# A change to a kernel

A Trainium2 kernel in raw Bass. Each change is traced through the code before it is run; then its result is given, and at the end why.

## The inputs

From the reference program:

~~~python
D_MODEL = 1024
BATCH = 1
SEQ = 256
DEPTH = 2
N_MIXERS = 2
NORM_EPS = 1e-6
GDN_K_HEADS = 8
GDN_V_HEADS = 16
GDN_HEAD_K = 128
GDN_HEAD_V = 128
GDN_CONV = 4
GDN_CHUNK = 64
GDN_QK = GDN_K_HEADS * GDN_HEAD_K
GDN_V = GDN_V_HEADS * GDN_HEAD_V
GDN_CONV_DIM = 2 * GDN_QK + GDN_V
GDN_PROJ = GDN_CONV_DIM + GDN_V + 2 * GDN_V_HEADS
SC_WIDTH = 2 * D_MODEL
SC_CONV = 3
SC_PROJ = 4 * SC_WIDTH
N_GDN_LAYERS = (DEPTH + 1) // 2
N_SC_LAYERS = DEPTH // 2
DEPTH_2 = 1
RET_HEADS = D_MODEL // 256
RET_QK_DIM = D_MODEL
RET_V_DIM = 2 * D_MODEL
RET_HEAD_QK = RET_QK_DIM // RET_HEADS
RET_HEAD_V = RET_V_DIM // RET_HEADS
RET_CHUNK = 128
ROPE_BASE = 10000.0
GN_EPS = 1e-5
CONV_DIM = D_MODEL
CONV_WIDTH = 31
LN_EPS = 1e-5
RMS_EPS = 1e-6
IN_SPLITS = (RET_QK_DIM, RET_QK_DIM, RET_V_DIM, RET_V_DIM, CONV_DIM, CONV_DIM, CONV_DIM, D_MODEL, D_MODEL)
IN_WIDTH = sum(IN_SPLITS)
_drawn_inputs = setup_inputs
def setup_inputs(seed=0):
    out = dict(first_inputs(seed))
    for name, value in second_inputs(seed + 1).items():
        if name != "x":
            out[name + "_2"] = value
    return out
def setup_inputs(seed=0):
    import zlib
    import numpy as np
    out = dict(_drawn_inputs(seed))
    spreads = {}
    factors = {'b_ada_2': 4.65,
     'pre_norm_g_2': 8.0,
     'conv_b_2': 23.637,
     'conv_ln_g_2': 8.0,
     'conv_ln_b_2': 42.948,
     'post_norm_g_2': 8.0}
    for name, (base, spread) in spreads.items():
        noise = np.random.default_rng([zlib.crc32(name.encode()), seed]).standard_normal(out[name].shape)
        drawn = base * np.exp(spread * noise) if base else spread * noise
        out[name] = __import__('jax').numpy.asarray(drawn.astype(out[name].dtype))
    for name, factor in factors.items():
        out[name] = (out[name] * factor).astype(out[name].dtype)
    return out
~~~

## The kernel

This version passes the check below. Parts that the changes do not touch are left out, as marked.

~~~python
import math
from contextlib import ExitStack
import numpy as np
import concourse.bass as bass
from concourse import mybir
F32 = mybir.dt.float32
F32R = mybir.dt.float32r
I32 = mybir.dt.int32
ACT = mybir.ActivationFunctionType
ALU = mybir.AluOpType
AX_X = mybir.AxisListType.X
P = 128
SEQ = 256
NT = SEQ // P
D = 1024
KT = D // P
KH2 = KT // 2
ROPE_BASE = 10000.0
RMS_EPS = 1e-6
NORM_EPS = 1e-5
VH, KH = 16, 8
# ... lines 22 to 28 left out
CW = 31
# ... lines 30 to 43 left out
CC = 256
RING = 4
PHASES = [("qkv", 16), ("z", 8), ("gdn_out", 8), ("sc_in", 32), ("sc_out", 8), ("glu", 8), ("qk", 8), ("v", 8),
# ... lines 47 to 50 left out
CW2 = 2 * CC
# ... lines 52 to 54 left out
COUNT = dict(PHASES)
# ... lines 56 to 60 left out
ADA = 3
# ... lines 62 to 80 left out
def build(nc, x_in, pre_norm_w, post_norm_w, gdn_w_in, gdn_conv_w, gdn_A_log, gdn_dt_bias, gdn_norm_w, gdn_w_out,
# ... lines 82 to 84 left out
    with ctx:
        def sem(name):
            return ctx.enter_context(nc.semaphore(name))
# ... lines 88 to 102 left out
        K = 1024
        o_raw = top[0]
        raw = [new(f"w_raw{s}", [P, KT, CC]) for s in range(RING)]
        w_hi = [new(f"w_hi{s}", [P, KH2, CC], F32R) for s in range(4)]
        w_lo = [new(f"w_lo{s}", [P, KH2, CC], F32R) for s in range(4)]
# ... lines 108 to 110 left out
        hT_hi, hT_lo = hT[:, :, 0, :], hT[:, :, 1, :]
# ... lines 112 to 115 left out
        ident, ones = const[:, C_ID, :], const[:, C_ONE, :]
# ... lines 117 to 120 left out
        bg = new("bg", [P, SEQ])
# ... lines 122 to 124 left out
        wdec = new("wdec", [P, VH])
        lnss, rk, epsq, lnr = (at(n, o_ada + 6 * K + 64 * s, [P, NT, KH]) for s, n in enumerate(("lnss", "rk", "epsq", "lnr")))
        ngk, nb = (at(n, o_ada + 6 * K + 256 + 128 * s, [P, NT, VH]) for s, n in enumerate(("ngk", "nb")))
        acols = new("acols", [P, 4])
        mod = new("mod", [P, 3 * KT])
        gain1, gain2 = new("gain1", [P, 2 * KT]), new("gain2", [P, KT])
        eps_r, eps_n = new("eps_r", [P, 1]), new("eps_n", [P, 1])
        warm = new("warm", [P, 3])
        ss, ms, part, rstd, yss = new("ss", [P, 4]), new("ms", [P, 4]), new("part", [P, 4]), new("rstd", [P, 4]), new("yss", [P, NT, D // CW2])
# ... lines 134 to 136 left out
        xn = at("xn", o_ar, [P, NT, D])
        hx = at("hx", o_ar + 8 * K, [P, KT, SEQ])
        junk = at("junk", o_ar + 8 * K, [P, NT, D])
        vecs = at("vecs", o_ada + 4 * K, [P, 4, P])
# ... lines 141 to 144 left out
        PT = at("PT", o_ar + 48 * K, [P, NT, VH, P])
# ... lines 146 to 151 left out
        LT = at("LT", o_yT, [P, NT, VH, P])
# ... lines 153 to 157 left out
        S = [qkvT[:, 0:VH, 0:P], S1[:, :, :]]
# ... lines 159 to 186 left out
        glu, rp1, rp2 = (at(n, o_t + 2 * s * K, [P, 2, SEQ]) for s, n in enumerate(("glu", "rp1", "rp2")))
        lnm = at("lnm", o_t + 7 * K, [P, 2, SEQ])
# ... lines 189 to 200 left out
        psum = ctx.enter_context(nc.psum_tensor("psum", [P, 8, 512], F32))
        def bank(b, inner=SEQ):
            return psum[:, b, :].rearrange("p (a n) -> p a n", n=inner)
        raw_ready = [sem(f"raw_ready{s}") for s in range(RING)]
        hi_ready, lo_ready = sem("hi_ready"), sem("lo_ready")
        half_done = sem("half_done")
        bank_free = sem("bank_free")
        ada_ready = [sem(f"ada_ready{s}") for s in range(ADA)]
        ada_used = sem("ada_used")
        x_loaded = [sem(f"x_loaded{t}") for t in range(NT)]
        vecs_loaded, small_loaded, ba_loaded, rope_loaded = (
            sem(n) for n in ("vecs_loaded", "small_loaded", "ba_loaded", "rope_loaded"))
        row_loaded, decay_loaded, cleared, padded = (
            sem(n) for n in ("row_loaded", "decay_loaded", "cleared", "padded"))
        small_turned, small_ready = sem("small_turned"), sem("small_ready")
        pre_ss, pre_rstd, xn_ready = sem("pre_ss"), sem("pre_rstd"), sem("xn_ready")
        turned, hx_ready, hhi_ready, h_ready = (
            sem(n) for n in ("turned", "hx_ready", "hhi_ready", "h_ready"))
        y_ready, post_rstd = sem("y_ready"), sem("post_rstd")
# ... lines 220 to 227 stand in the diff
        nbT_ready, blocks_out, turned_out, solve_loaded = (
            sem(n) for n in ("nbT_ready", "blocks_out", "turned_out", "solve_loaded"))
        tap0, tap_step, qkv_ready = sem("tap0"), sem("tap_step"), sem("qkv_ready")
# ... lines 231 to 233 left out
        bg_turned, bgt_ready, eg_ready = sem("bg_turned"), sem("bgt_ready"), sem("eg_ready")
        sq_ready, l2_sum, epsq_ready = sem("sq_ready"), sem("l2_sum"), sem("epsq_ready")
        v_turned, vb_ready, k_turned, ktok_ready = (
# ... lines 237 to 245 stand in the diff
        w6_done, z6_ready, s6_done, s6_ready = (
            sem(n) for n in ("w6_done", "z6_ready", "s6_done", "s6_ready"))
        kdec_ready, u_done, u_ready, o0_done, s1_done, s1_ready = (
# ... lines 249 to 256 left out
        mod_done, mod_ready, gain2_ready = sem("mod_done"), sem("mod_ready"), sem("gain2_ready")
# ... lines 258 to 264 left out
        cv_step, mean_done, xc_ready, a2_ready, var_done, ln_step = (
            sem(n) for n in ("cv_step", "mean_done", "xc_ready", "a2_ready", "var_done", "ln_step"))
# ... lines 267 to 274 stand in the diff
        step_b = BS * P + BS
        step_h = NB * step_b
        l_dram = nc.dram_tensor("l_scratch", (NT * VH * step_h,), F32, kind="Internal").ap()
# ... lines 278 to 280 left out
        g_dram = nc.dram_tensor("g_scratch", (VH, SEQ), F32, kind="Internal").ap()
# ... lines 282 to 298 left out
        def _(sp):
# ... lines 300 to 303 left out
            def chunk(g, slot, src, wait=True):
                if wait:
                    sp.wait_ge(lo_ready, g * 2 - 2 * (RING - 1))
                o = raw[slot][:, :, :] if src.shape[-1] == CC else wide(raw[slot])
                sp.dma_start(o, src).then_inc(raw_ready[slot], 16)
            def phase(name, where, with_ada=False, start=0, of=cols):
                g0 = FIRST[name]
                def step(i):
                    for j in range(4):
                        w, r0, c = where(i, j)
                        g = i * 4 + (g0 + j)
                        chunk(g, j, of(w, r0, c))
                        if with_ada and j < ADA:
                            if not isinstance(i, int):
                                sp.wait_ge(ada_used, i * ADA + (j + 1))
                            sp.dma_start(ada[j][:, :], w_ada_2[0][bass.ds(i * P, P), j * D:(j + 1) * D]).then_inc(ada_ready[j], 16)
                if with_ada:
                    step(0)
                    start = 1
                if COUNT[name] // 4 - start > 1:
                    with sp.Fori(start, COUNT[name] // 4) as i:
                        step(i)
                else:
# ... lines 327 to 337 stand in the diff
            sp.dma_start(vecs[:, 0, :], gdn_conv_w[0].rearrange("j (n p) -> (j n) p", p=P)).then_inc(taps_loaded, 16)
            sp.dma_start(raw[0][:, KH2:KT, :], qkv_cols(0)[:, KH2:KT, :]).then_inc(raw_ready[0], 16)
            chunk(1, 1, qkv_cols(1), wait=False)
            chunk(2, 2, qkv_cols(2), wait=False)
            ba0 = GQKV + GV
            sp.wait_ge(padded, 1)
            sp.dma_start(ba_raw[:, :, 0:VH], cols(gdn_w_in[0], 0, ba0, VH)).then_inc(ba_loaded, 16)
            sp.dma_start(ba_raw[:, :, G_ROW:G_ROW + VH], cols(gdn_w_in[0], 0, ba0 + VH, VH)).then_inc(ba_loaded, 16)
            chunk(3, 3, qkv_cols(3), wait=False)
            for at_row, v in ((V_PRE2, pre_norm_g_2), (V_BADA, b_ada_2), (V_CB, conv_b_2),
                              (V_LG, conv_ln_g_2), (V_LB, conv_ln_b_2), (V_C, c_2)):
                n = v.shape[0] * v.shape[1] // P
                sp.dma_start(vecs[at_row:at_row + n, 1, :], v.rearrange("l (k p) -> (l k) p", p=P)).then_inc(vecs_loaded, 16)
            sp.dma_start(vecs[V_SC:P, 1, :], sc_conv_w[0].rearrange("j (n p) -> (j n) p", p=P)).then_inc(vecs_loaded, 16)
            sp.dma_start(vecs[:, 2, :], conv_w_2[0, 0:16].rearrange("j (n p) -> (j n) p", p=P)).then_inc(vecs_loaded, 16)
            sp.dma_start(vecs[0:120, 3, :], conv_w_2[0, 16:CW].rearrange("j (n p) -> (j n) p", p=P)).then_inc(vecs_loaded, 16)
            sp.dma_start(acols[G_ROW:G_ROW + VH, 0:1], gdn_A_log.rearrange("l h -> h l")).then_inc(small_loaded, 16)
# ... lines 355 to 445 left out
        def _(pe):
            def product(o, l_hi, l_lo, r_hi, r_lo, start, stop):
# ... lines 448 to 454 stand in the diff
                    s = j % 2 * 2 + h
                    pe.wait_ge(lo_ready, i * 8 + (2 * (g0 + j) + h + 1))
                    for m in range(2):
# ... lines 458 to 470 stand in the diff
                    pe.wait_ge(lo_ready, i * 8 + (2 * (g0 + j) + h + 1))
                    for m in range(2):
# ... lines 473 to 480 stand in the diff
            def wide_piece(g, h, m, b, a_hi, a_lo, k, start, stop):
                s, mine = g % 2 * 2 + h, slice(m * P, (m + 1) * P)
                for e in range(2):
                    ka = k + 2 * h + e
                    mm = product(psum[:, b + m, :], a_hi[:, ka, mine], a_lo[:, ka, mine], wide(w_hi[s])[:, e, :], wide(w_lo[s])[:, e, :],
                                 start and h == 0 and e == 0, stop and h == 1 and e == 1)
                return mm
            def wide_half(g, h, b, a_hi, a_lo, k, start, stop, operand=None):
                if operand is not None:
                    pe.wait_ge(operand[0], operand[1] + k // 2 + h + 1)
                pe.wait_ge(lo_ready, 2 * g + h + 1)
                for m in range(NT):
                    mm = wide_piece(g, h, m, b, a_hi, a_lo, k, start, stop)
                mm.then_inc(half_done, 1)
# ... lines 495 to 506 left out
            def wide_phase(name, a_hi, a_lo, operand=None, beside=None, upto=None):
                g0 = FIRST[name]
                for c in range(upto or COUNT[name]):
# ... lines 510 to 512 left out
                    elif c % 2 == 0:
                        pe.wait_ge(bank_free, g + 2)
# ... lines 515 to 519 left out
            def wide_deep(name, a_hi, a_lo, operand, start=0, beside=None):
                g0 = FIRST[name]
                for c in range(start, COUNT[name]):
                    if c % 4 == 0:
                        pe.wait_ge(bank_free, g0 + c // 2 + 2)
                    if c == COUNT[name] - 1 and beside is None:
                        wide_last(g0 + c, c // 4 * 2, a_hi, a_lo, c % 4 * KH2)
                        return
                    for h in range(2):
# ... lines 529 to 548 stand in the diff
            def keep_clock(times):
                for _ in range(times):
                    pe.matmul(bank(1, P)[:, 0:C_LOW + 1, :], ident, const[:, 0:C_LOW + 1, :], start=True, stop=True)
            def pre_norm(n, fill=(0, 0)):
                for t in range(NT):
                    keep_clock(fill[t])
                    for k in range(KT):
                        if k % KH2 == 0:
                            pe.wait_ge(xn_ready, (NT * n + t) * 2 + k // KH2 + 1)
# ... lines 558 to 563 stand in the diff
            pre_norm(0)
            pe.wait_ge(taps_loaded, 16)
            pe.transpose(psum[:, 3, 0:P], vecs[:, 0, :], ident).then_inc(small_turned, 1)
            def squares(n):
                pe.wait_ge(sq_ready, n + 1)
                for m in range(2):
# ... lines 570 to 587 left out
            def beside_qkv(c):
# ... lines 589 to 595 left out
                if c == 3:
# ... lines 597 to 600 left out
                    mm.then_inc(small_turned, 1)
                if c == 5:
                    pe.wait_ge(g_ready, NT)
                    for t in range(NT):
                        mm = pe.transpose(bank(6, P)[:, t, :], bg[:, t * P:(t + 1) * P], ident)
                    mm.then_inc(bg_turned, 1)
                    pe.matmul(psum[:, 6, SEQ:SEQ + VH], bg[:, P - 1:P].to_broadcast([P, P]), ident[:, G_ROW:G_ROW + VH], start=True,
                              stop=True).then_inc(bg_turned, 1)
                for n in KEYS.get(c, ()):
                    keys_by_queries(n // NT, n % NT)
# ... lines 611 to 617 stand in the diff
                    pe.wait_ge(lt_ready, NT * NPAIR)
                if c < 4:
                    squares(4 + c)
                if c == 0:
                    for n in range(2):
                        for a in range(HG):
                            mm = pe.transpose(bank(5 + n, P)[:, a, :], qkvT[:, KT + HG * n + a, 0:P], ident)
                        mm.then_inc(k_turned, 1)
                if 1 <= c < 5:
                    pe.wait_ge(qkv_ready, COUNT["qkv"])
# ... lines 628 to 735 left out
            for r in range(ROUNDS):
# ... lines 737 to 756 left out
                if r >= OUT_FROM:
                    c, h = (r - OUT_FROM) // 2, (r - OUT_FROM) % 2
                    wide_half(FIRST["gdn_out"] + c, h, 0, yT_hi, yT_lo, c * KH2, c == 0, False, (y_op_ready, 0))
            wide_deep("gdn_out", yT_hi, yT_lo, (y_op_ready, 0), start=(ROUNDS - OUT_FROM) // 2)
# ... lines 761 to 767 stand in the diff
            for q in range(P // BS):
                mm = pe.matmul(psum[q * BS:(q + 1) * BS, 0, 0:3 * KT], fold[:, :], mod_p[:, :, q], start=True, stop=True)
            mm.then_inc(mod_done, 1)
            pre_norm(2, (4, 0))
# ... lines 772 to 783 stand in the diff
                    pe.wait_ge(rp_step, 2 * RH)
                if c < RH:
                    b = psum[:, 4 + c, :]
                    for o, keys, queries in ((b[:, 0:SEQ], slice(0, P), slice(0, SEQ)), (b[:, SEQ:SEQ + P], slice(P, SEQ), slice(P, SEQ))):
# ... lines 788 to 857 left out
        def _(act):
            def split_hi(g0, i, j, h):
                if isinstance(i, int) and g0 + 4 * i + j >= CHUNKS:
                    return
                slot = j % RING
                if h == 0 and (g0, i, j) != (0, 0, 0):
                    act.wait_ge(raw_ready[slot], i * 16 + 16 * ((g0 + j) // RING + 1))
                act.wait_ge(half_done, i * 8 + (2 * (g0 + j) + h + 1))
                act.activation(w_hi[j % 2 * 2 + h][:, :, :], raw[slot][:, h * KH2:(h + 1) * KH2, :], ACT.Copy).then_inc(hi_ready, 1)
# ... lines 867 to 869 left out
            def chunks(name, each=None, unroll=False, ahead=0, held=0, upto=None):
                g0 = FIRST[name]
                def step(i):
                    for j in range(4 if upto is None else min(4, upto - 4 * i)):
                        if not unroll or ahead <= 4 * i + j < COUNT[name] - held:
                            split_ahead(g0, i, j)
                        elif held and 4 * i + j == COUNT[name] - 1:
                            split_hi(g0, i, j + 1, 1)
                        if j == 0 and name in HANDED and READ_BY[name] == "act":
                            act.wait_ge(bank_free, 4 + g0)
                        if each is not None:
                            each(i, j, i * 8 + (2 * (g0 + j) + 6))
# ... lines 882 to 886 left out
            def x_square(n, t, q):
                c = slice(q * CW2, (q + 1) * CW2)
                if n == 0:
                    act.wait_ge(x_loaded[t], 16)
                else:
                    act.wait_ge(x_ready, (NT * (n - 1) + t) * OUT_PIECES + q + 1)
                act.activation(junk[:, t, c], x[:, t, c], ACT.Square, scale=D ** -0.5, accum_out=ss[:, 2 * t + q:2 * t + q + 1]).then_inc(pre_ss, 1)
            def x_root(n, t):
# ... lines 895 to 918 stand in the diff
                if n == 0:
                    split_hi(0, 0, 1, 0)
            def y_square(n, b, block, t):
                return act.activation(junk[:, t, block * CW2:(block + 1) * CW2], psum[:, b + t, :], ACT.Square, scale=D ** -0.5,
                                      accum_out=yss[:, t, block:block + 1])
            def y_root(t):
                return act.activation(ms[:, 2 + t:3 + t], yss[:, t, 1:2], ACT.Sqrt, bias=part[:, 2 + t:3 + t]).then_inc(post_std, 1)
            def y_norm(n, name):
                mid, last = (COUNT[name] - 2 if n == 2 else COUNT[name] // 2 - 1), COUNT[name] - 1
                def each(i, j, done):
                    c = 4 * i + j
                    if c == mid:
                        act.wait_ge(half_done, done)
# ... lines 932 to 971 left out
            def exps(n):
# ... lines 973 to 977 left out
                for e in range(2):
                    two = PT[:, c, HG * p + 2 * e:HG * p + 2 * e + 2, :]
                    i = act.activation(two, two, ACT.Exp, scale=1.0 if n in FALLS_ORDER else -1.0, bias=lnr[:, c, 2 * p + e:2 * p + e + 1])
                i.then_inc(e_ready, 1)
            def keep_scores(n):
                act.wait_ge(kq_ready, n + 1)
                kq = psum[:, KEY_BANK[n], :].rearrange("p (e s n) -> p e s n", e=2, s=2)
                act.activation(kept[:, (n - LATE) // 2, (n - LATE) % 2, :, :], kq[:, :, 0, :], ACT.Copy).then_inc(e_ready, 1)
            def silu(c):
                act.wait_ge(bank_free, 4 + c + 1)
                act.activation(qkvT[:, 2 * QKV[c]:2 * QKV[c] + 2, :], cacc[c % 2][:, :, :], ACT.Silu).then_inc(qkv_ready, 1)
            def squares(n):
# ... lines 990 to 993 left out
                act.activation(sq[n % 2][:, :, :], qkvT[:, 2 * QKV[n]:2 * QKV[n] + 2, :], ACT.Square).then_inc(sq_ready, 1)
            act.activation(warm[:, 0:1], eps_r[:, :], ACT.Silu)
            for c in range(COUNT["qkv"]):
                split_hi(0, 0, c + 1, 1)
                if c == 6:
# ... lines 999 to 1005 stand in the diff
                    gate_exps()
                for n in EXPS.get(c, ()):
# ... lines 1008 to 1010 left out
                split_hi(0, 0, c + 2, 0)
                if c == 11:
                    act.wait_ge(small_turned, 4)
                    act.activation(nbT[:, :], psum[0:NT * VH, 6, 0:P], ACT.Copy).then_inc(nbT_ready, 1)
                if c == 3:
                    act.wait_ge(small_loaded, SMALL)
                    act.wait_ge(ba_done, 1)
                    act.wait_ge(cleared, 1)
                    act.activation(bg[0:VH, :], psum[0:VH, 6, 0:SEQ], ACT.Sigmoid).then_inc(beta_ready, 1)
# ... lines 1020 to 1135 left out
            def sc_each(i, j, done):
# ... lines 1137 to 1143 left out
                act.wait_ge(half_done, done)
                act.wait_ge(bank_free, i * 4 + (4 + g + j - 1))
                act.activation(sc_part[:, j % 2, :, :], psum[:, 2 * j:2 * j + 2, SEQ:2 * SEQ], ACT.Copy).then_inc(sc_act, 1)
                if j == 3:
                    act.wait_ge(bank_free, i * 4 + (4 + g + 4))
                    act.activation(sc_z[:, :, :], sc_zs[:, :, :], ACT.Silu).then_inc(sc_act, 1)
                    act.wait_ge(sc_step, i * 6 + 6)
                    act.activation(yT_hi[:, bass.ds(i * 2, 2), :], sc_yz[:, :, :], ACT.Copy).then_inc(yhi_ready, 1)
            chunks("sc_in", sc_each)
            halves = y_norm(1, "sc_out")
            def beside_sc_out(i, j, done):
                halves(i, j, done)
                if i == 1 and j == 0:
                    act.wait_ge(ang_step, ANGLE_STEPS)
# ... lines 1158 to 1164 stand in the diff
                    act.wait_ge(half_done, done)
                    act.activation((glu, rp1)[j // 2][:, :, :], bank(j), ACT.Sigmoid).then_inc(glu_ready, 1)
            chunks("glu", glu_each)
            chunks("qk")
            def tokens_out(dst, func):
                def each(i, j, done):
                    if j % 2:
                        act.wait_ge(half_done, done)
                        act.activation(dst[:, :, bass.ds(i * 1024 + j // 2 * CW2, CW2)], psum[:, j - 1:j + 1, :], func).then_inc(bank_free, 2)
                return each
            def channels_out(dst, func):
                def each(i, j, done):
                    act.wait_ge(half_done, done)
                    act.activation(dst[:, bass.ds(i * 8 + 2 * j, 2), :], bank(j), func).then_inc(bank_free, 1)
# ... lines 1179 to 1213 left out
            def layer_norm(i, j, done):
# ... lines 1215 to 1223 left out
                if c == 4:
                    for n in range(KT):
                        act.wait_ge(lns_ready, n // 2 + 1)
                        act.activation(cv[:, n, :], cv[:, n, :], ACT.Silu, scale=par[:, 1, V_LG + n:V_LG + n + 1],
                                       bias=par[:, 1, V_LB + n:V_LB + n + 1]).then_inc(lna_ready, 1)
# ... lines 1229 to 1250 left out
        def _(pool):
# ... lines 1252 to 1259 left out
            def mask(n):
                p, c = n // NT, n % NT
                mine = PT[:, c, HG * p:HG * (p + 1), :]
# ... lines 1263 to 1305 left out
        def _(dve):
            def part_lo(o, whole, hi):
                return dve.tensor_tensor(o, whole, hi.bitcast(F32), ALU.subtract)
            def split_lo(g0, i, j, h):
                if isinstance(i, int) and g0 + 4 * i + j >= CHUNKS:
                    return
                s = j % 2 * 2 + h
                dve.wait_ge(hi_ready, i * 8 + (2 * (g0 + j) + h + 1))
                part_lo(w_lo[s][:, :, :], raw[j % RING][:, h * KH2:(h + 1) * KH2, :], w_hi[s][:, :, :]).then_inc(lo_ready, 1)
            def chunks(name, each=None, unroll=False, before_last=None, ahead=0, held=0, upto=None, lead=None):
# ... lines 1316 to 1318 left out
                def step(i):
                    for j in range(4 if upto is None else min(4, upto - 4 * i)):
                        if not unroll or ahead <= 4 * i + j:
                            split_lo(g0, i, j + 1, 1)
                            if not held or 4 * i + j < COUNT[name] - 1:
                                split_lo(g0, i, j + 2, 0)
                        if j == 0 and name in HANDED and READ_BY[name] == "dve":
                            dve.wait_ge(bank_free, 4 + g0)
                        if each is not None:
                            each(i, j, i * 8 + (2 * (g0 + j) + 6))
# ... lines 1329 to 1337 left out
            def x_part(n, t):
                dve.wait_ge(pre_ss, (NT * n + t) * 2 + 1)
                dve.tensor_scalar(part[:, t:t + 1], ss[:, 2 * t:2 * t + 1], RMS_EPS, None, ALU.add).then_inc(pre_rstd, 1)
            def x_rstd(n, t):
                dve.wait_ge(pre_std, NT * n + t + 1)
                dve.reciprocal(rstd[:, t:t + 1], ms[:, t:t + 1]).then_inc(pre_rstd, 1)
            def normed(n, t):
                dve.wait_ge(pre_rstd, (NT * n + t) * 2 + 2)
                for q in range(2):
                    c = slice(q * CW2, (q + 1) * CW2)
# ... lines 1348 to 1358 stand in the diff
                        i = dve.tensor_scalar(hx[:, k, :], bank(4 + kp)[:, k % 2, :], gain(k), shift(k), ALU.mult, ALU.add)
                    i.then_inc(hx_ready, 1)
                for kp in range(KT // 2):
# ... lines 1362 to 1368 stand in the diff
                    else:
                        for k in (2 * kp, 2 * kp + 1):
                            i = dve.scalar_tensor_tensor(out=hT_lo[:, k, :], in0=bank(4 + kp)[:, k % 2, :], scalar=gain(k),
                                                         in1=hT_hi[:, k, :].bitcast(F32), op0=ALU.mult, op1=ALU.subtract)
                    i.then_inc(h_ready, 1)
                    if n == 0 and kp == KT // 4 - 1:
                        split_lo(0, 0, 0, 1)
                if n == 0:
                    between()
# ... lines 1378 to 1382 left out
            def x_next(n, t, scaled):
                dve.wait_ge(post_std, NT * n + t + 1)
                dve.reciprocal(rstd[:, 2 + t:3 + t], ms[:, 2 + t:3 + t]).then_inc(post_rstd, 1)
# ... lines 1386 to 1391 left out
            def y_norm(n, name, between=None):
                mid, last = (COUNT[name] - 2 if n == 2 else COUNT[name] // 2 - 1), COUNT[name] - 1
                g0 = FIRST[name]
                def each(i, j, done):
# ... lines 1396 to 1401 left out
                    if c == last:
# ... lines 1403 to 1415 left out
                        if n < 2:
                            x_rstd(n + 1, 1)
                            normed(n + 1, 1)
# ... lines 1419 to 1421 left out
            dve.memset(eps_r[:, :], RMS_EPS)
            dve.memset(eps_n[:, :], NORM_EPS)
# ... lines 1424 to 1432 stand in the diff
            pre_norm(0, lambda k: gain1[:, k:k + 1], between=between)
            split_lo(0, 0, 1, 0)
            dve.wait_ge(small_ready, 2)
            gr = slice(G_ROW, G_ROW + VH)
# ... lines 1437 to 1460 left out
            def products(n):
# ... lines 1462 to 1465 left out
                mine, theirs = (o[:, c, HG * p:HG * (p + 1), :].rearrange("p (e h) n -> p e h n", h=2) for o in (PT, LT))
# ... lines 1467 to 1472 left out
            def late_product(n):
# ... lines 1474 to 1476 left out
                mine = PT[:, c, HG * p:HG * (p + 1), :].rearrange("p (e h) n -> p e h n", h=2)
                q = kept[:, (n - LATE) // 2, (n - LATE) % 2, :, :].rearrange("p e (h n) -> p e h n", h=1).to_broadcast([P, 2, 2, P])
                dve.tensor_tensor(mine, mine, q, ALU.mult).then_inc(pt_ready, 1)
            for c in range(COUNT["qkv"]):
                if c == 6:
# ... lines 1482 to 1485 left out
                    dve.tensor_scalar(lnr[:, :, :], lnss[:, :, :], -0.5, None, ALU.mult).then_inc(ngk_ready, 1)
                    dve.wait_ge(ngk_ready, 1)
                    for t in range(NT):
                        i = dve.tensor_tensor(twos(ngk[:, t, :]), over(lnr[:, t, :], P, 2), twos(bgt[:, t, gr]), ALU.subtract)
# ... lines 1490 to 1496 stand in the diff
                split_lo(0, 0, c + 1, 1)
                for n in FALLS_V.get(c, ()):
                    falls(n)
                split_lo(0, 0, c + 2, 0)
                if c == 3:
                    dve.wait_ge(small_loaded, SMALL)
                    dve.wait_ge(ba_done, 1)
                    dve.tensor_scalar(gz[gr, :], psum[gr, 6, 0:SEQ], acols[gr, 1:2], None, ALU.add).then_inc(gate_v, 1)
# ... lines 1505 to 1507 left out
                    dve.scalar_tensor_tensor(out=gs[gr, :], in0=gz[gr, :], scalar=0.0, in1=gs[gr, :], op0=ALU.max, op1=ALU.add).then_inc(gate_v, 1)
# ... lines 1509 to 1528 left out
            def solve_op(j, second):
# ... lines 1530 to 1532 left out
                mine = outer[:, 0:n * m].rearrange("p (r c) -> p r c", c=m)
# ... lines 1534 to 1700 left out
            def modulation(n):
                before = ADA * (KT + 1) + 1 + 2 * n
# ... lines 1703 to 1746 left out
            def conv_op(pair, tap, e):
                n, step = 2 * pair + e, 2 * CW * pair + 2 * tap + e
# ... lines 1749 to 1828 left out
            def split_two(q):
                for kp in (2 * q, 2 * q + 1):
                    pair = slice(2 * kp, 2 * kp + 2)
                    dve.wait_ge(yhi_ready, 2 * KT + kp + 1)
                    part_lo(yT_lo[:, pair, :], bank(4 + kp % 4), yT_hi[:, pair, :]).then_inc(y_op_ready, 1)
# ... lines 1834 to 1840 left out
            def layer_norm(i, j, done):
                c = 4 * i + j
                if c == 0:
# ... lines 1844 to 1857 stand in the diff
                if c == 5:
                    for q, pair in enumerate(pairs):
                        dve.wait_ge(lna_ready, 2 * q + 2)
                        dve.tensor_tensor(cv[:, pair, :], cv[:, pair, :], zc[:, pair, :], ALU.mult).then_inc(lnz_ready, 1)
                if j == 3:
                    dve.wait_ge(half_done, done)
                    o = gab[:, :, i * CW2:(i + 1) * CW2]
                    dve.tensor_tensor(o, psum[:, 2 * i:2 * i + 2, :], o, ALU.mult).then_inc(bank_free, 4)
                if c == 6:
                    for q, pair in enumerate(pairs):
                        dve.wait_ge(chi_ready, q + 1)
                        part_lo(cT_lo[:, pair, :], cv[:, pair, :], cT_hi[:, pair, :]).then_inc(cop_ready, 1)
# ... lines 1870 to 1939 left out
~~~

## The check

Each version is built for the chip and then run in the instruction-level simulator with its race detector on. The run must end, and the outputs must be finite and agree with the reference within bounds. A version can fail by a data race, a semaphore race, a deadlock, NaN or inf, wrong values, a read of memory that it has not written, or a refusal by the build. The simulator fills memory that was never written with NaN and refuses most reads of bytes that still belong to an earlier tile.

## Change 1, to the kernel above

~~~diff
--- before.py
+++ after.py
@@ -220,8 +220,8 @@
         x_ready = sem("x_ready")
         out_done = sem("out_done")
         y_squared, first_done = sem("y_squared"), sem("first_done")
-        post_std, pre_std, ln_rstd, o_std, gn_std = (
-            sem(n) for n in ("post_std", "pre_std", "ln_rstd", "o_std", "gn_std"))
+        post_std, pre_std, o_std, gn_std = (
+            sem(n) for n in ("post_std", "pre_std", "o_std", "gn_std"))
         taps_loaded = sem("taps_loaded")
         ident_loaded, gain_loaded = sem("ident_loaded"), sem("gain_loaded")
         lnss_ready, ngk_ready, nb_ready = sem("lnss_ready"), sem("ngk_ready"), sem("nb_ready")
@@ -237,9 +237,9 @@
             sem(n) for n in ("v_turned", "vb_ready", "k_turned", "ktok_ready"))
         grow_loaded, kq_ready, fall_ready, e_ready, lt_ready, pt_ready, masked = (
             sem(n) for n in ("grow_loaded", "kq_ready", "fall_ready", "e_ready", "lt_ready", "pt_ready", "masked"))
-        wd_sub, filled = sem("wd_sub"), sem("filled")
+        filled = sem("filled")
         solve_step, tc_loaded = sem("solve_step"), sem("tc_loaded")
-        half_loaded = sem("half_loaded")
+        half_loaded, quarter_hi, quarter_lo = sem("half_loaded"), sem("quarter_hi"), sem("quarter_lo")
         s_loaded = [sem(f"s_loaded{c}") for c in range(NT)]
         w5_done, z5_ready, t5_done, t5_ready = (
             sem(n) for n in ("w5_done", "z5_ready", "t5_done", "t5_ready"))
@@ -267,8 +267,8 @@
         lna_ready, lns_ready, lnz_ready = sem("lna_ready"), sem("lns_ready"), sem("lnz_ready")
         chi_ready, cop_ready, mg_ready, mhi_ready, mop_ready = (
             sem(n) for n in ("chi_ready", "cop_ready", "mg_ready", "mhi_ready", "mop_ready"))
-        qs_done, o1_ready, gn_rec, ln_mean = (
-            sem(n) for n in ("qs_done", "o1_ready", "gn_rec", "ln_mean"))
+        qs_done, o1_ready, gn_rec, ln_scalars = (
+            sem(n) for n in ("qs_done", "o1_ready", "gn_rec", "ln_scalars"))
         mg_turned = sem("mg_turned")
         gate_diag, gate_row, row_mul = sem("gate_diag"), sem("gate_row"), sem("row_mul")
         block = ctx.enter_context(nc.Block())
@@ -327,11 +327,10 @@
                     step(start)
             def load_x(t):
                 sp.dma_start(x[:, t, :], x_in[0, t * P:(t + 1) * P, :]).then_inc(x_loaded[t], 16)
-            load_x(0)
+            for t in range(NT):
+                load_x(t)
             sp.dma_start(const[:, 0:2, :], masks[:, 0:2, :]).then_inc(ident_loaded, 16)
             sp.dma_start(vecs[V_PRE:V_PRE + 2 * KT, 1, :], pre_norm_w.rearrange("l (k p) -> (l k) p", p=P)).then_inc(gain_loaded, 16)
-            for t in range(1, NT):
-                load_x(t)
             def qkv_cols(c):
                 return cols(gdn_w_in[0], 0, QKV[c] * CC)
             sp.dma_start(raw[0][:, 0:KH2, :], qkv_cols(0)[:, 0:KH2, :]).then_inc(half_loaded, 16)
@@ -448,7 +447,31 @@
                 pe.matmul(o, l_hi, r_hi, start=start, stop=False, skip_group_check=True)
                 pe.matmul(o, l_hi, r_lo, start=False, stop=False, skip_group_check=True)
                 return pe.matmul(o, l_lo, r_hi, start=False, stop=stop, skip_group_check=True)
-            def chunk(i, g0, j, a_hi, a_lo, operand=None):
+            def first_chunk(g, n, o_hi, o_lo, apart):
+                pe.wait_ge(bank_free, g + 1)
+                for h in range(2):
+                    s = g % 2 * 2 + h
+                    if g == 0 and h == 0:
+                        pe.wait_ge(quarter_lo, 1)
+                    else:
+                        pe.wait_ge(lo_ready, 2 * g + h + 1)
+                    for k in range(h * KH2, (h + 1) * KH2):
+                        if g == 0 and k == 2:
+                            pe.wait_ge(lo_ready, 1)
+                        pe.wait_ge(hhi_ready, KT * n + k + 1)
+                        for m in range(2):
+                            mine = slice(m * P, (m + 1) * P)
+                            pe.matmul(o_hi[:, m, :], w_hi[s][:, k % KH2, mine], hT_hi[:, k, :], start=k == 0 and (m == 0 or apart), stop=False,
+                                      skip_group_check=True)
+                            pe.matmul(o_hi[:, m, :], w_lo[s][:, k % KH2, mine], hT_hi[:, k, :], start=False, stop=False, skip_group_check=True)
+                    for k in range(h * KH2, (h + 1) * KH2):
+                        if k % 2 == 0:
+                            pe.wait_ge(h_ready, KT // 2 * n + k // 2 + 1)
+                        for m in range(2):
+                            mine = slice(m * P, (m + 1) * P)
+                            mm = pe.matmul(o_lo[:, m, :], w_hi[s][:, k % KH2, mine], hT_lo[:, k, :], start=False, stop=k == KT - 1, skip_group_check=True)
+                    mm.then_inc(half_done, 1)
+            def chunk(i, g0, j, a_hi, a_lo):
                 o = bank(j)
                 pe.wait_ge(bank_free, i * 4 + (g0 + j + 1))
                 for h in range(2):
@@ -458,13 +481,10 @@
                         mine = slice(m * P, (m + 1) * P)
                         for k in range(KH2):
                             ka = h * KH2 + k
-                            if operand is not None and m == 0 and k % 2 == 0:
-                                ready, before = operand
-                                pe.wait_ge(ready, before + ka // 2 + 1)
                             mm = product(o[:, m, :], w_hi[s][:, k, mine], w_lo[s][:, k, mine], a_hi[:, ka, :], a_lo[:, ka, :],
                                          m == 0 and ka == 0, ka == KT - 1)
                     mm.then_inc(half_done, 1)
-            def chunk_apart(i, g0, j, operand=None):
+            def chunk_apart(i, g0, j):
                 pe.wait_ge(bank_free, i * 4 + (g0 + j + 1))
                 for h in range(2):
                     s = j % 2 * 2 + h
@@ -473,8 +493,6 @@
                         o, mine = psum[:, 2 * j + m, :], slice(m * P, (m + 1) * P)
                         for k in range(KH2):
                             ka = h * KH2 + k
-                            if operand is not None and m == 0 and k % 2 == 0:
-                                pe.wait_ge(operand[0], operand[1] + ka // 2 + 1)
                             pe.matmul(o, w_hi[s][:, k, mine], hT[:, ka, :, :], start=ka == 0, stop=False, skip_group_check=True)
                             mm = pe.matmul(o[:, 0:SEQ], w_lo[s][:, k, mine], hT_hi[:, ka, :], start=False, stop=ka == KT - 1, skip_group_check=True)
                     mm.then_inc(half_done, 1)
@@ -529,20 +547,26 @@
                         wide_half(g0 + c, h, c // 4 * 2, a_hi, a_lo, c % 4 * KH2, c % 4 == 0, c % 4 == 3, operand if c < 4 else None)
                     if beside is not None:
                         beside(c)
-            def phase(name, a_hi, a_lo, operand=None, beside=None):
+            def phase(name, a_hi, a_lo, beside=None, first=None):
                 g0 = FIRST[name]
                 if name in ("sc_in", "glu"):
                     pe.wait_ge(bank_free, 4 + g0)
                 def step(i):
                     for j in range(4):
-                        if name == "sc_in":
-                            chunk_apart(i, g0, j, operand if j == 0 else None)
+                        if isinstance(i, int) and i == 0 and j == 0 and first is not None:
+                            first_chunk(g0, *first)
+                        elif name == "sc_in":
+                            chunk_apart(i, g0, j)
                         else:
-                            chunk(i, g0, j, a_hi, a_lo, operand if j == 0 else None)
+                            chunk(i, g0, j, a_hi, a_lo)
                         if beside is not None:
                             beside(4 * i + j)
                 if beside is not None:
                     for i in range(COUNT[name] // 4):
+                        step(i)
+                elif first is not None:
+                    step(0)
+                    with pe.Fori(1, COUNT[name] // 4) as i:
                         step(i)
                 else:
                     loop(pe, COUNT[name] // 4, step)
@@ -558,6 +582,11 @@
                         mm = pe.transpose(bank(4 + k // 2, P)[:, k % 2 * NT + t, :], xn[:, t, k * P:(k + 1) * P], ident)
                         if t == NT - 1 and k % 2:
                             mm.then_inc(turned, 1)
+            def warm_up(times):
+                for _ in range(times):
+                    pe.matmul(psum[:, 1, 0:SEQ], bg[:, 0:P], bg[:, :], start=True, stop=True)
+            pe.wait_ge(cleared, 1)
+            warm_up(6)
             pe.wait_ge(ident_loaded, 16)
             pe.wait_ge(gain_loaded, 16)
             pe.transpose(psum[:, 7, 0:2 * KT], vecs[0:2 * KT, 1, :], ident[0:2 * KT, 0:2 * KT]).then_inc(small_turned, 1)
@@ -611,7 +640,7 @@
                 if c == 10:
                     pe.wait_ge(nb_ready, 1)
                     pe.transpose(psum[0:NT * VH, 6, 0:P], nb[:, :, :].rearrange("p t n -> p (t n)"), ident).then_inc(small_turned, 1)
-            phase("qkv", hT_hi, hT_lo, operand=(h_ready, 0), beside=beside_qkv)
+            phase("qkv", hT_hi, hT_lo, beside=beside_qkv, first=(0, bank(0), bank(0), False))
             def beside_z(c):
                 if c == 0:
                     pe.wait_ge(pt_ready, LATE)
@@ -761,7 +790,7 @@
             pe.wait_ge(bank_free, 4 + FIRST["gdn_out"] + 4)
             pre_norm(1, (5, 0))
             keep_clock(1)
-            phase("sc_in", hT_hi, hT_lo, operand=(h_ready, KT // 2))
+            phase("sc_in", hT_hi, hT_lo, first=(1, psum[:, 0:2, 0:SEQ], psum[:, 0:2, SEQ:2 * SEQ], True))
             wide_deep("sc_out", yT_hi, yT_lo, (y_op_ready, KT))
             pe.wait_ge(ada_used, MOD_PARTS)
             pe.wait_ge(bank_free, 4 + FIRST["sc_out"] + 4)
@@ -772,12 +801,12 @@
             keep_clock(1)
             def gate_rows(c):
                 if c == 4:
-                    pe.wait_ge(hhi_ready, 3 * (KT // 2))
+                    pe.wait_ge(hhi_ready, 3 * KT)
                     pe.wait_ge(gate_diag, 1)
                     for k in range(KT):
                         mm = pe.matmul(bank(4 + k // 4, P)[:, k % 4, :], ones, gdiag[:, k, :], start=True, stop=True)
                     mm.then_inc(gate_row, 1)
-            phase("glu", hT_hi, hT_lo, operand=(h_ready, KT), beside=gate_rows)
+            phase("glu", hT_hi, hT_lo, beside=gate_rows, first=(2, bank(0), bank(0), False))
             phase("qk", hT_hi, hT_lo)
             def scores(c):
                 if c == 0:
@@ -895,24 +924,32 @@
                 act.wait_ge(pre_ss, (NT * n + t) * 2 + 2)
                 act.wait_ge(pre_rstd, (NT * n + t) * 2 + 1)
                 act.activation(ms[:, t:t + 1], ss[:, 2 * t + 1:2 * t + 2], ACT.Sqrt, bias=part[:, t:t + 1]).then_inc(pre_std, 1)
-            def pre_norm(n, gain=None):
+            def pre_norm(n, gain, shift=None):
                 if n == 0:
                     for t in range(NT):
-                        for q in range(2):
-                            x_square(n, t, q)
-                        x_root(n, t)
+                        act.wait_ge(x_loaded[t], 16)
+                        act.activation(junk[:, t, 0:CW2], x[:, t, 0:CW2], ACT.Square, scale=D ** -0.5, accum_out=ss[:, t:t + 1]).then_inc(pre_ss, 2)
+                        act.wait_ge(pre_ss, 2 * t + 2)
+                        act.wait_ge(pre_rstd, 2 * t + 1)
+                        act.activation(ms[:, t:t + 1], ss[:, t:t + 1], ACT.Sqrt, bias=part[:, t:t + 1]).then_inc(pre_std, 1)
+                    act.wait_ge(small_turned, 1)
+                    act.activation(gain1[:, :], psum[:, 7, 0:2 * KT], ACT.Copy).then_inc(small_ready, 1)
                     act.wait_ge(half_loaded, 16)
-                    split_hi(0, 0, 0, 0)
+                    act.wait_ge(half_done, 1)
+                    for q, done in ((0, quarter_hi), (1, hi_ready)):
+                        two = slice(2 * q, 2 * q + 2)
+                        act.activation(w_hi[0][:, two, :], raw[0][:, two, :], ACT.Copy).then_inc(done, 1)
                     act.wait_ge(small_ready, 1)
+                if n == 2:
+                    act.wait_ge(mod_ready, 1)
+                    act.wait_ge(gain2_ready, 1)
                 for kp in range(KT // 2):
-                    if n < 2:
-                        act.wait_ge(turned, KT // 2 * n + kp + 1)
-                        for k in range(2):
-                            i = act.activation(hT_hi[:, 2 * kp + k, :], bank(4 + kp)[:, k, :], ACT.Copy, scale=gain(2 * kp + k))
-                    else:
-                        act.wait_ge(hx_ready, kp + 1)
-                        i = act.activation(hT_hi[:, 2 * kp:2 * kp + 2, :], hx[:, 2 * kp:2 * kp + 2, :], ACT.Copy)
-                    i.then_inc(hhi_ready, 1)
+                    act.wait_ge(turned, KT // 2 * n + kp + 1)
+                    for k in (2 * kp, 2 * kp + 1):
+                        if shift is None:
+                            act.activation(hT_hi[:, k, :], bank(4 + kp)[:, k % 2, :], ACT.Copy, scale=gain(k)).then_inc(hhi_ready, 1)
+                        else:
+                            act.activation(hT_hi[:, k, :], bank(4 + kp)[:, k % 2, :], ACT.Identity, scale=gain(k), bias=shift(k)).then_inc(hhi_ready, 1)
                     if n == 0 and kp == KT // 4 - 1:
                         act.wait_ge(raw_ready[0], 16)
                         split_hi(0, 0, 0, 1)
@@ -999,7 +1036,7 @@
                     act.wait_ge(l2_sum, KT // 2)
                     act.activation(lnss[:, :, :].rearrange("p t n -> p (t n)"), psum[:, 7, 0:NT * KH], ACT.Ln, bias=eps_r[:, :]).then_inc(lnss_ready, 1)
                 if c == 7:
-                    act.wait_ge(wd_sub, 1)
+                    act.wait_ge(ngk_ready, 3)
                 for n in FALLS.get(c, ()):
                     falls(n)
                 if c == 8:
@@ -1158,7 +1195,7 @@
                     act.activation(trig[:, :, :], turn[:, :, :], ACT.Sin).then_inc(trig_ready, 1)
                     act.activation(warm[:, 0:1], eps_r[:, :], ACT.Sqrt)
             chunks("sc_out", beside_sc_out, unroll=True, held=1)
-            pre_norm(2)
+            pre_norm(2, lambda k: gain2[:, k:k + 1], lambda k: mod[:, k:k + 1])
             split_hi(FIRST["glu"], 0, 1, 0)
             def glu_each(i, j, done):
                 if j % 2 == 0:
@@ -1348,11 +1385,27 @@
                     dve.tensor_scalar(xn[:, t, c], x[:, t, c], rstd[:, t:t + 1], None, ALU.mult).then_inc(xn_ready, 1)
             def pre_norm(n, gain, shift=None, between=None):
                 if n == 0:
-                    for t in range(NT):
-                        x_part(n, t)
-                        x_rstd(n, t)
-                        normed(n, t)
-                    split_lo(0, 0, 0, 0)
+                    def part_first(t):
+                        dve.wait_ge(x_loaded[t], 16)
+                        dve.tensor_tensor_reduce(junk[:, t, CW2:D], x[:, t, CW2:D], x[:, t, CW2:D], 1.0 / D, RMS_EPS, ALU.mult, ALU.add,
+                                                 part[:, t:t + 1]).then_inc(pre_rstd, 1)
+                    def normed_half(t, q):
+                        dve.wait_ge(pre_rstd, 2 * t + 2)
+                        c = slice(q * CW2, (q + 1) * CW2)
+                        dve.tensor_scalar(xn[:, t, c], x[:, t, c], rstd[:, t:t + 1], None, ALU.mult).then_inc(xn_ready, 1)
+                    part_first(0)
+                    x_rstd(0, 0)
+                    normed_half(0, 0)
+                    part_first(1)
+                    normed_half(0, 1)
+                    x_rstd(0, 1)
+                    for q in range(2):
+                        normed_half(1, q)
+                    dve.wait_ge(quarter_hi, 1)
+                    part_lo(w_lo[0][:, 0:2, :], raw[0][:, 0:2, :], w_hi[0][:, 0:2, :]).then_inc(quarter_lo, 1)
+                    dve.wait_ge(hi_ready, 1)
+                    part_lo(w_lo[0][:, 2:KH2, :], raw[0][:, 2:KH2, :], w_hi[0][:, 2:KH2, :]).then_inc(lo_ready, 1)
+                    dve.wait_ge(small_ready, 1)
                 def shifted(kp):
                     dve.wait_ge(turned, KT // 2 * n + kp + 1)
                     for k in (2 * kp, 2 * kp + 1):
@@ -1362,7 +1415,7 @@
                     if shift is not None and kp % 2 == 0:
                         shifted(kp)
                         shifted(kp + 1)
-                    dve.wait_ge(hhi_ready, KT // 2 * n + kp + 1)
+                    dve.wait_ge(hhi_ready, KT * n + 2 * kp + 2)
                     if shift is not None:
                         pair = slice(2 * kp, 2 * kp + 2)
                         i = part_lo(hT_lo[:, pair, :], hx[:, pair, :], hT_hi[:, pair, :])
@@ -1424,9 +1477,6 @@
             dve.memset(bg[:, :], 0.0).then_inc(cleared, 1)
             dve.memset(gain2[:, 0:1], 0.0).then_inc(bank_free, 4)
             dve.memset(gain2[:, 1:2], 0.0).then_inc(half_done, 4)
-            dve.wait_ge(small_turned, 1)
-            dve.tensor_copy(gain1[:, :], psum[:, 7, 0:2 * KT]).then_inc(small_ready, 1)
-            dve.wait_ge(small_ready, 1)
             def between():
                 dve.wait_ge(small_turned, 2)
                 dve.tensor_copy(par[:, 0, :], psum[:, 3, 0:P]).then_inc(small_ready, 1)
@@ -1490,7 +1540,7 @@
                     i.then_inc(ngk_ready, 1)
                     dve.wait_ge(ngk_ready, 2)
                     dve.wait_ge(bg_turned, 2)
-                    dve.tensor_tensor(wdec[:, :], psum[:, 6, SEQ:SEQ + VH], ngk[:, 0, :], ALU.add).then_inc(wd_sub, 1)
+                    dve.tensor_tensor(wdec[:, :], psum[:, 6, SEQ:SEQ + VH], ngk[:, 0, :], ALU.add).then_inc(ngk_ready, 1)
                 if c == 2:
                     dve.wait_ge(ba_hi_ready, 1)
                     part_lo(ba_lo[:, :, :], ba_raw[:, :, :], ba_hi[:, :, :]).then_inc(ba_lo_ready, 1)
@@ -1844,14 +1894,14 @@
                     assert not conv_ops
                 if c == 1:
                     dve.wait_ge(mean_done, 1)
-                    dve.tensor_scalar(lnm[:, 0, :], psum[:, 6, 0:SEQ], 1.0 / D, None, ALU.mult).then_inc(ln_mean, 1)
-                    dve.wait_ge(ln_mean, 1)
+                    dve.tensor_scalar(lnm[:, 0, :], psum[:, 6, 0:SEQ], 1.0 / D, None, ALU.mult).then_inc(ln_scalars, 1)
+                    dve.wait_ge(ln_scalars, 1)
                     for pair in pairs:
                         dve.tensor_tensor(cv[:, pair, :], cv[:, pair, :], mean, ALU.subtract).then_inc(xc_ready, 1)
                 if c == 4:
                     dve.wait_ge(ln_step, 1)
-                    dve.reciprocal(lnm[:, 1, :], lnm[:, 1, :]).then_inc(ln_rstd, 1)
-                    dve.wait_ge(ln_rstd, 1)
+                    dve.reciprocal(lnm[:, 1, :], lnm[:, 1, :]).then_inc(ln_scalars, 1)
+                    dve.wait_ge(ln_scalars, 2)
                     dve.wait_ge(xc_ready, KT // 2)
                     for pair in pairs:
                         dve.tensor_tensor(cv[:, pair, :], cv[:, pair, :], inv, ALU.mult).then_inc(lns_ready, 1)
~~~

### Trace

1. Inventory, in diff order.
 - Semaphores: `ln_rstd`, `wd_sub` and `ln_mean` go; `quarter_hi`, `quarter_lo` and `ln_scalars` come.
 - SP: both x loads are issued before the identity and gain loads.
 - PE: `first_chunk` is new; `operand` leaves `chunk` and `chunk_apart`; `phase` takes `first`; `warm_up(6)` writes bank 1 from `bg`; three `phase` calls change; the gate wait becomes `3 * KT`.
 - ACT `pre_norm`: for n=0 the squares and roots are rewritten, the `gain1` copy from bank 7 arrives, and the weight split goes by quarters. For n=2 it reads banks 4..7 with `Identity` in place of `hx`.
 - ACT c==7: waits `ngk_ready` 3.
 - DVE: `part_first` uses `tensor_tensor_reduce` on half of `junk`; `normed_half` is new; the `hhi_ready` count changes; the `gain1` copy and its waits go; `wdec` and the layer-norm scalars share semaphores.

2. Counts in the n=0 norm. DVE runs `part_first(0)` (`pre_rstd` 1), `x_rstd(0, 0)` (2), `part_first(1)` (3), `x_rstd(0, 1)` (4). ACT waits `2 * t + 1`, that is 1 and 3. `normed_half` waits 2 and 4. `pre_ss` rises by 2 per tile to 4, so the n=1 wait `(NT * n + t) * 2 + 1` = 5 still fits. ACT's square sums half 0 into `ss[:, t]` and DVE's reduction puts half 1 plus the epsilon into `part[:, t]`; the root adds both. The halves of `junk` are disjoint. Each number matches its producer.

3. Quarter split. ACT writes k-tiles 0,1 of `w_hi[0]` and raises `quarter_hi`, then 2,3 and raises `hi_ready` to 1. DVE follows with `quarter_lo`, then `lo_ready` 1. In `first_chunk`, g=0,h=0 waits `quarter_lo` 1 and at k==2 `lo_ready` 1; h=1 waits `lo_ready` 2. The added `half_done` 1 on ACT is met by DVE's memset that adds 4. No cycle appears: DVE reaches that memset before its norm.

4. Warm-up. `pe.wait_ge(cleared, 1)` follows the memset of all of `bg`, so the operands are written. Bank 1 is used next by PE itself in chunk 1 with a start flag. Closed.

5. Who orders the move of the gain copy from DVE to ACT? PE writes the gains with `pe.transpose(psum[:, 7, 0:2 * KT], ...)` and raises `small_turned`. Before, DVE copied bank 7 into `gain1` ahead of every `xn_ready` increment, and PE's wait on `xn_ready` therefore covered the copy. Now the reader is `act.activation(gain1[:, :], psum[:, 7, 0:2 * KT], ACT.Copy)`, placed after both ACT roots.

 PE goes on to `pre_norm(0)`, t=0. At k=4 it waits `xn_ready` 2, and k=6 executes `pe.transpose(bank(4 + k // 2, P)[:, k % 2 * NT + t, :], ...)`: bank 7, slot 0, columns 0 to 127. That overlaps columns 0 to 15, which hold the gains.

6. Does `xn_ready` 2 imply that ACT has copied? Its producers are `normed_half(0, 0)` and `normed_half(0, 1)`. They need `pre_rstd` 2, which needs `pre_std` 1, ACT's first root. The copy stands behind ACT's second root, which itself waits for `pre_rstd` 3. Nothing DVE does before `xn_ready` 2 waits for that root or for `small_ready`. PE's lines from `small_turned` to k=6 hold waits on `xn_ready` only, and `keep_clock(0)` does nothing. After `part_first(1)`, ACT runs root and copy while DVE runs `normed_half(0, 1)` and PE transposes k=4,5,6: two unordered paths. PE's write of bank 7 and ACT's read are unordered in the same bytes, and if the write goes first `gain1` receives activations. For t=1 `xn_ready` 3 implies only the second root, not the copy. The suspicion stands.

7. The n=2 norm. ACT formerly waited `hx_ready` and read `hx` in SBUF. Now it waits `turned, KT // 2 * n + kp + 1` and reads `bank(4 + kp)`. DVE's `shifted(kp)` waits for the same `turned` value and reads the same bank into `hx`. For kp=0 both want `turned` 9 and then read bank 4; DVE's `hhi_ready` wait comes after its reads. `mod_ready` and `gain2_ready` delay ACT but do not wait for `hx_ready`. The Trainium skill's PSUM page counts ScalarE read against VectorE read of one bank and quadrant as a collision, even on disjoint columns. This is a second unordered bank access.
 For n=0 and 1 DVE reads bank `4 + kp` only after `hhi_ready` `KT * n + 2 * kp + 2`, when both ACT reads are complete, so no such overlap arises there.

8. `first_chunk` accumulation. For qkv and glu `o_hi` and `o_lo` are both `bank(0)`; start is set only at k=0, m=0, so m=1 finds cleared bits in the same bank and overwrites. For sc_in m selects bank 0 or 1, and `apart` starts both; columns 256 to 511 get their first write without start after the clear, hence overwrite. The zero region on the PSUM page of the Trainium skill covers the whole bank, which agrees. `half_done` rises once per half, as before, and the `Fori(1, ...)` resumes with i*8 and i*4 offsets.

9. `hhi_ready` totals 8 per norm: the last DVE wait for n=1 is 8+6+2=16, and the gate wait is 24. `h_ready` keeps 4 per norm, matching `KT // 2 * n + k // 2 + 1`.

10. Merged semaphores. `ngk_ready` goes 1, 2, then 3 at `wdec`, all on DVE, each preceded by a wait for the earlier count; ACT's wait for 3 matches. `ln_scalars` goes 1, then 2, with waits 1 and 2. The left-out lines may hold other readers of these, but the printed ones agree.

11. Weighing. Sums, counts and accumulation flags hold. Two places lose ordering: bank 7's gains, read by ACT while PE may overwrite them, and banks 4..7 read by ACT and DVE together at n=2. The first is met earliest, in the opening norm, and no wait closes it on any schedule; wrong gains would be its consequence rather than a separate fault. The forecast is a reported data race on PSUM bank 7.

Verdict before the run: it fails with a data race (chance of passing: 5 in 100).

### Result

The version failed with a data race.

~~~text
PsumBankConflict: PSUM bank conflict (core 0): Activation READ(psum) and the earlier PE WRITE(psum) both use PSUM bank 7, partitions 0-31, and nothing orders them: the earlier instruction is PE instruction #15 and engine Activation is only synchronized with PE instructions through #7.
Prior Instruction I-889 :  PE Matmult out=[dt.float32@psum_set+3840:[[4096, 128], [1, 128]]] in=[dt.float32@const_69_set:[[384, 128], [1, 128]], dt.float32@xn_103_set+896:[[2048, 128], [1, 128]]] start_tensor_calc=True stop_tensor_calc=True is_transpose=True tile_size=(128, 128) tile_position=(0, 0) 
Current Instruction I-5519 : ACT Activation wait:S[small_turned]>=1 out=[dt.float32@gain1_86_set:[[16, 128], [1, 16]]] in=[dt.float32@psum_set+3584:[[4096, 128], [1, 16]], 0, 1, 0] func=ActivationFunctionType.Copy  update:S[small_ready]++1
~~~

## Trying a fix

Steps 5 and 6 found this: ACT reads the gains in bank 7 unordered with PE #15, tile 0's `k=7` transpose at 3840; ACT knows only #7, the gain transpose. An untouched bank 2 cures it. Step 7's ACT and DVE reads need `hhi_ready` ordering.

~~~diff
--- before.py
+++ after.py
@@ -590,5 +590,5 @@
             pe.wait_ge(ident_loaded, 16)
             pe.wait_ge(gain_loaded, 16)
-            pe.transpose(psum[:, 7, 0:2 * KT], vecs[0:2 * KT, 1, :], ident[0:2 * KT, 0:2 * KT]).then_inc(small_turned, 1)
+            pe.transpose(psum[:, 2, 0:2 * KT], vecs[0:2 * KT, 1, :], ident[0:2 * KT, 0:2 * KT]).then_inc(small_turned, 1)
             pre_norm(0)
             pe.wait_ge(taps_loaded, 16)
@@ -934,5 +934,5 @@
                         act.activation(ms[:, t:t + 1], ss[:, t:t + 1], ACT.Sqrt, bias=part[:, t:t + 1]).then_inc(pre_std, 1)
                     act.wait_ge(small_turned, 1)
-                    act.activation(gain1[:, :], psum[:, 7, 0:2 * KT], ACT.Copy).then_inc(small_ready, 1)
+                    act.activation(gain1[:, :], psum[:, 2, 0:2 * KT], ACT.Copy).then_inc(small_ready, 1)
                     act.wait_ge(half_loaded, 16)
                     act.wait_ge(half_done, 1)
@@ -1408,4 +1408,5 @@
                     dve.wait_ge(small_ready, 1)
                 def shifted(kp):
+                    dve.wait_ge(hhi_ready, KT * n + 2 * kp + 2)
                     dve.wait_ge(turned, KT // 2 * n + kp + 1)
                     for k in (2 * kp, 2 * kp + 1):
~~~

The opening norm writes banks 4 to 7, 1 and 3, never 2. `first_chunk` waits for `hhi_ready`, which follows ACT's gain copy, before chunk 2 can write bank 2. At n=2 DVE waits for 18, 20, 22 and 24, which ACT raises without needing `hx_ready`, so no cycle appears. No semaphore's total changes. The remaining risk is the left-out lines: the counts of `mod_ready` and `gain2_ready`, and other users of `junk`. Chance of passing: 77 in 100.

The patched version failed with a data race.

~~~text
RaceCondition: Single-core race (core 0)
READ(hx_104) without proper synchronization with prior op WRITE(hx_104) which is DVE instruction #657, but this READ is only synchronized with DVE instructions through #655.
Prior Instruction I-7925 : DVE TensorScalarPtr wait:S[turned]>=9 out=[dt.float32@hx_104_set:[[2048, 128], [1, 256]]] in=[dt.float32@psum_set+2048:[[4096, 128], [1, 256]], dt.float32@gain2_87_set:[[8, 128], [1, 1]], dt.float32@mod_85_set:[[24, 128], [1, 1]]] op0=AluOpType.mult reverse0=False op1=AluOpType.add reverse1=False apply_transpose=False is_tensor_scalar_addr=False is_scalar_tensor_tensor=False is_tensor_tensor_scan=False negate_second_output=False 
[cut]
~~~

### A second try, on top of the first

The first try's faults are gone: the run passed the gain copy and reached the norm with `shift`. A fault they hid now shows. DVE #657, `shifted(0)`'s write at `hx` offset 0, is unordered with a later read of `hx`, synchronized only through #655. The message is cut before the reader; the printed read is DVE's `part_lo(hT_lo[:, pair, :], hx[:, pair, :], hT_hi[:, pair, :])`. ACT formerly waited `hx_ready` `kp + 1` before raising `hhi_ready`, so DVE's `hhi_ready` wait also covered its own write. The change's direct PSUM read removed that link, and program order gives no completion. DVE can itself wait for `hx_ready` `kp + 1` before each subtraction; putting that wait back on ACT ahead of `hhi_ready` would form a cycle with the `hhi_ready` wait now in `shifted`.

~~~diff
--- before.py
+++ after.py
@@ -1420,4 +1420,5 @@
                     if shift is not None:
                         pair = slice(2 * kp, 2 * kp + 2)
+                        dve.wait_ge(hx_ready, kp + 1)
                         i = part_lo(hT_lo[:, pair, :], hx[:, pair, :], hT_hi[:, pair, :])
                     else:
~~~

`hx_ready` rises once per `shifted(kp)`, on its second write, so `kp + 1` covers both k-tiles of the pair. `shifted(kp)` and `shifted(kp + 1)` stand before the subtraction, so DVE waits only for work already issued and no cycle forms. The later increment follows the counted one on DVE. The remaining risk lies after this norm, where the first two runs have not reached: the merged `ln_scalars` and left-out readers. Chance of passing: 86 in 100.

The patched version passed the check.

The simulator run confirms the three edits together; the patched version was not run on a chip. They cure the reported races. The `hhi_ready` wait in `shifted` was not tested alone. It lets DVE read each bank only after ACT has read it, while ACT may already read the next bank, and `shifted(1)` holds the first subtraction until ACT's second pair. The first try's "The remaining risk is the left-out lines" was false, since the `hx` race stood in printed lines.

## Why change 1 failed

By the Trainium skill's PSUM page, two engines' accesses to one bank and quadrant need order, even on disjoint columns. DVE's copy ahead of every `xn_ready` increment supplied it. The `hx` race is a DVE read after a DVE write with no wait or explicit drain to order them; ACT's `hx_ready` wait had carried that order. On a chip, the bank overlap raises `PSUM_COLLISION` and spoils the read, and k=6 can overwrite the gains first.

The trace in hindsight. The forecast named the reported race. Steps 5 and 6 decided it: `xn_ready` 2 does not imply the copy. They chose k=6, which overlaps the gain bytes; k=7 in the message shares only the bank, and both are unordered with the read. Step 7 found the unordered ACT and DVE reads at n=2, which no run reported. Step 11's "Two places lose ordering" counts one too few: step 7 saw that ACT no longer waits for `hx_ready`, but not that DVE's own read of `hx` had relied on that wait. The failing run left the doubts about `first_chunk` and the merged semaphores open; the patched version keeps both, and the check accepts them.

To carry over. When a PSUM read moves to another engine or later in its queue, list the other engines' accesses to the same bank and quadrants, whatever columns they touch, and check that each is ordered before or after the moved read, since the old reader's place may have supplied the order. When a wait is dropped, look also for an engine that relied on it to see its own write complete.
